# A change to a kernel

A Trainium2 kernel in Tile. Each change is traced through the code before it is run; then its result is given, and at the end why.

## The inputs

From the reference program:

~~~python
D_MODEL = 2048
BATCH = 1
SEQ = 256
DEPTH = 1
PLE_DIM = 256
N_HEADS = 16
HEAD_DIM = 128
D_ATTN = N_HEADS * HEAD_DIM
D_RNN = ((4 * D_MODEL // 3 + 255) // 256) * 256
N_RNN_BLOCKS = 16
RNN_BLOCK = D_RNN // N_RNN_BLOCKS
CONV_WIDTH = 4
LRU_C = 8.0
D_FF = ((8 * D_MODEL + 3 * 256 - 1) // (3 * 256)) * 256
Q_BLOCK = 128
EPS = 1e-6
IN_WIDTHS = (D_RNN, D_RNN, D_ATTN, D_ATTN, D_ATTN, D_MODEL, D_MODEL)
D_IN = sum(IN_WIDTHS)
IN_SPLIT_POINTS = tuple(int(v) for v in np.cumsum(IN_WIDTHS)[:-1])
DEPTH_2 = 2
D_MIX = D_MODEL
A_HEADS = 4
A_HEAD_DIM = 128
A_QK_HALF = A_HEAD_DIM // 2
D_A = A_HEADS * A_HEAD_DIM
B_HEADS = 8
B_HEAD_DIM = 128
D_B = B_HEADS * B_HEAD_DIM
DILATED_PATTERNS = ((128, 1), (512, 4), (2048, 16))
D_C = D_MIX - D_A - D_B
CONV_WIDTH_2 = 31
BLOCK = 128
N_BUCKETS = 32
MAX_DISTANCE = 2048
N_ATTN_HEADS = A_HEADS + B_HEADS
ALPHA = (2 * DEPTH_2) ** 0.25
BETA = (8 * DEPTH_2) ** -0.25
EPS_2 = 1e-5
D_IN_2 = sum(IN_SIZES)
def setup_inputs(seed=0):
    out = dict(first_inputs(seed))
    for name, value in second_inputs(seed + 1).items():
        if name != "x":
            out[name + "_2"] = value
    return out
def setup_inputs(seed=0):
    import zlib
    import numpy as np
    out = dict(_drawn_inputs(seed))
    spreads = {}
    factors = {'g_mix': 5.259,
     'b_rg_a': 8.0,
     'b_rg_x': 8.0,
     'q_gain': 8.0,
     'k_gain': 8.0,
     'g_ffn': 4.262,
     'g_ple': 27.907,
     'diff_lambda_2': 6.755,
     'diff_head_gain_2': 43.367,
     'conv_b_2': 8.0,
     'conv_ln_g_2': 41.856,
     'conv_ln_b_2': 38.124}
    for name, (base, spread) in spreads.items():
        noise = np.random.default_rng([zlib.crc32(name.encode()), seed]).standard_normal(out[name].shape)
        drawn = base * np.exp(spread * noise) if base else spread * noise
        out[name] = __import__('jax').numpy.asarray(drawn.astype(out[name].dtype))
    for name, factor in factors.items():
        out[name] = (out[name] * factor).astype(out[name].dtype)
    return out
~~~

## The kernel

This version passes the check below. Parts that the changes do not touch are left out, as marked.

~~~python
import math
from collections import deque
from contextlib import ExitStack
import numpy as np
import concourse.bass as bass
from concourse import mybir
from concourse._compat import with_exitstack
F32 = mybir.dt.float32
F32R = mybir.dt.float32r
AF = mybir.ActivationFunctionType
OP = mybir.AluOpType
AX = mybir.AxisListType
T = 256
D = 2048
KD = D // 128
D_RNN = 2816
KR = D_RNN // 128
RNN_BLOCK = 176
H1 = 16
D_FF = 5632
KF = D_FF // 128
EPS = 1e-6
EPS_2 = 1e-5
LRU_C = 8.0
DEPTH_2 = 2
A_H, B_H = 4, 8
TAPS = 31
ALPHA = (2 * DEPTH_2) ** 0.25
N_BUCKETS = 32
MAX_DISTANCE = 2048
NEG = -1e30
G = 8
LA = 3
N_CHUNKS = 7852
NT = -(-N_CHUNKS // G)
COL_XR, COL_GR, COL_Q, COL_K, COL_V, COL_GA, COL_GB = 0, 22, 44, 60, 76, 92, 108
C2_AQ, C2_AK, C2_AV, C2_AG = 0, 4, 8, 12
C2_BQ, C2_BK, C2_BV, C2_BG = 16, 24, 32, 40
C2_CU, C2_CGLU, C2_CG = 48, 52, 56
VW = 512
VEC = {}
def _vec_layout():
    at = 0
    for name, n in (
        ("g_mix", KD), ("conv_w", 4 * KR), ("conv_b", KR), ("b_rg_a", KR), ("b_rg_x", KR),
        ("lru_lambda", KR), ("q_gain", 1), ("k_gain", 1), ("g_ffn", KD), ("g_ple", KD),
        ("head_gain0", 1), ("head_gain1", 1), ("dw0", 4 * TAPS), ("dw1", 4 * TAPS),
        ("cb0", 4), ("cb1", 4), ("clg0", 4), ("clg1", 4), ("clb0", 4), ("clb1", 4),
        ("ln0", 2 * KD), ("ln1", 2 * KD), ("lam0", 256), ("lam1", 256),
    ):
        VEC[name] = (at, n)
        at += n
    return at
NV = _vec_layout()
def rg_span(m):
    lo = (m * 128) // RNN_BLOCK * RNN_BLOCK
    hi = min(((m * 128 + 127) // RNN_BLOCK + 1) * RNN_BLOCK, D_RNN)
    return range(lo // 128, (hi - 1) // 128 + 1)
@with_exitstack
def hybrid_kernel(ctx, tc, wst, xin, pin, vec, cst, relb, onehot, out, order):
    nc = tc.nc
    V, S, PE = nc.vector, nc.scalar, nc.tensor
    fix = ctx.enter_context(tc.tile_pool(name="fix", bufs=1))
    pool = ctx.enter_context(tc.tile_pool(name="pool", bufs=1))
    wp = ctx.enter_context(tc.tile_pool(name="wp", bufs=1))
    ps = ctx.enter_context(tc.tile_pool(name="ps", bufs=1, space=bass.MemoryType.PSUM))
    dram = ctx.enter_context(tc.tile_pool(name="dram", bufs=1, space=bass.MemoryType.DRAM))
    ctx.enter_context(tc.manual_schedule(engines={mybir.EngineType.PE}))
    SETS = {AF.Ln: "natural_log_exp_and_others", AF.Exp: "natural_log_exp_and_others",
            AF.Sigmoid: "sigmoid_and_others", AF.Tanh: "sigmoid_and_others",
            AF.Silu: "silu_and_others", AF.Sqrt: "sqrt_and_others",
            AF.Gelu_apprx_tanh: "gelu_apprx_tanh_and_others"}
    epoch = {"set": None, "ins": []}
    after = mybir.DependencyInfo(mybir.DependencyClass.NoSync, mybir.DependencyReason.DATA)
    def act(o, i, func, **kw):
        if func not in SETS:
            return S.activation(o, i, func, **kw)
        if SETS[func] != epoch["set"]:
            p = S.preload_act_table_set(SETS[func]).ins
            for q in epoch["ins"]:
                tc.add_manual_dep(p, q.name, after, reason="table order")
            epoch["set"], epoch["ins"] = SETS[func], [p]
        r = S.activation(o, i, func, **kw)
        tc.add_manual_dep(r.ins, epoch["ins"][0].name, after, reason="table order")
        epoch["ins"].append(r.ins)
        return r
    uid = [0]
    def nm(s):
        uid[0] += 1
        return f"{s}_{uid[0]}"
    def ct(dt=F32, cols=256):
        return pool.tile([128, cols], dt, name=nm("c"), tag="c", bufs=107)
    def wt(cols=384):
        return pool.tile([128, cols], F32, name=nm("w"), tag="w", bufs=11)
    def st(cols=2):
        return pool.tile([128, cols], F32, name=nm("s"), tag="s", bufs=24)
    def pm(cols=256):
        return ps.tile([128, cols], F32, name=nm("pm"), tag="mm", bufs=4)
    def pa(cols=512):
        return ps.tile([128, cols], F32, name=nm("pa"), tag="at", bufs=2)
    def pst(cols=512):
        return ps.tile([128, cols], F32, name=nm("pst"), tag="st", bufs=2)
    x = fix.tile([128, KD, T], F32, name="x")
    sv = fix.tile([128, NV], F32, name="sv")
    cs = fix.tile([128, 640], F32, name="cs")
    gm = fix.tile([128, KD], F32, name="gm")
# ... lines 107 to 110 left out
    onesD = fix.tile([128, 128], F32, name="onesD")
    ones5 = fix.tile([128, 128], F32, name="ones5")
    ones1 = fix.tile([128, 128], F32, name="ones1")
    negones = fix.tile([128, 128], F32, name="negones")
    e6 = fix.tile([128, 1], F32, name="e6")
    e5 = fix.tile([128, 1], F32, name="e5")
    one = fix.tile([128, 1], F32, name="one")
# ... lines 118 to 121 left out
    def vcol(name, j=0):
        at, n = VEC[name]
        assert j < n
        return sv[:, at + j:at + j + 1]
    hi_t, lo_t = {}, {}
    state = {"prep": LA + 1}
    def prep(t):
        raw = wp.tile([128, G * 128], F32, name=nm("raw"), tag="raw", bufs=LA + 2)
        nc.sync.dma_start(raw, wst[t])
        h = wp.tile([128, G * 128], F32R, name=nm("whi"), tag="whi", bufs=LA + 1)
        lo = wp.tile([128, G * 128], F32R, name=nm("wlo"), tag="wlo", bufs=LA + 1)
        n = 2 if t == 0 else 1
        for j in range(n):
            s = slice(j * G * 128 // n, (j + 1) * G * 128 // n)
            with tc.high_priority():
                act(h[:, s], raw[:, s], AF.Copy)
                V.tensor_tensor(lo[:, s], raw[:, s], h[:, s].bitcast(F32), op=OP.subtract)
        hi_t[t], lo_t[t] = h, lo
    def wnext(key, kr, mc, n=1):
        i = len(order)
        t, c = divmod(i, G)
        assert c + n <= G
        while state["prep"] <= min(t + LA, NT - 1):
            prep(state["prep"])
            state["prep"] += 1
        for j in range(n):
            order.append((key, kr, mc + j))
        for old in [o for o in hi_t if o < t]:
            del hi_t[old], lo_t[old]
        s = slice(c * 128, (c + n) * 128)
        return hi_t[t][:, s], lo_t[t][:, s]
    def mm3(o, w, a, first, last):
        wh, wl = w
        ah, al = a
        PE.matmul(o, wh, ah, start=first, stop=False)
        PE.matmul(o, wh, al, start=False, stop=False)
        PE.matmul(o, wl, ah, start=False, stop=last)
    sides = deque()
    def nothing():
        pass
    def side(n=1):
        for _ in range(n):
            if sides:
                sides.popleft()()
    def flush():
        while sides:
            sides.popleft()()
    def proj(key, mc, ops, krs=None, cols=256):
        o = pm(cols)
        krs = list(krs if krs is not None else range(len(ops)))
        for j, (kr, a) in enumerate(zip(krs, ops)):
            mm3(o, wnext(key, kr, mc), a, j == 0, j == len(ops) - 1)
        return o
    def proj4(keys, ops, cols=256, hooks={}):
        os = [pm(cols) for _ in keys]
        for kr, a in enumerate(ops):
            if kr in hooks:
                hooks[kr]()
            for o, (key, mc) in zip(os, keys):
                mm3(o, wnext(key, kr, mc), a, kr == 0, kr == len(ops) - 1)
        return os
    def vproj(key, mc, ops, scale_cols, sides_between=True):
        os = [pm(512) for _ in range(2)]
        for kr, (ah, al) in enumerate(ops):
            wh, wl = wnext(key, kr, mc, 4)
            first, last = kr == 0, kr == len(ops) - 1
            for b, o in enumerate(os):
                tb = slice(b * 128, (b + 1) * 128)
                PE.matmul(o, ah[:, tb], wh, start=first, stop=False)
                PE.matmul(o, ah[:, tb], wl, start=False, stop=False)
                PE.matmul(o, al[:, tb], wh, start=False, stop=last)
            if sides_between and kr % 4 == 3:
                side()
        v = []
        for b, o in enumerate(os):
            row = []
            for j in range(2):
                t = ct()
                src = o[:, j * 256:(j + 1) * 256]
                if scale_cols is None:
                    act(t, src, AF.Copy)
                else:
                    act(t, src, AF.Copy, scale=scale_cols[:, b:b + 1])
                row += [t[:, 0:128], t[:, 128:256]]
            v.append(row)
        return v
    def split(src):
        h, lo = ct(F32R), ct(F32R)
        act(h, src, AF.Copy)
        V.tensor_tensor(lo, src, h.bitcast(F32), op=OP.subtract)
        return h, lo
    def split_g(src, gcol):
        h, lo = ct(F32R), ct(F32R)
        act(h, src, AF.Copy, scale=gcol)
        V.scalar_tensor_tensor(lo, src, gcol, h.bitcast(F32), op0=OP.mult, op1=OP.subtract)
        return h, lo
    def rsqrt(ms, eps, mk):
        y0, s = mk(), mk()
        act(y0, ms, AF.Ln, bias=eps_t[eps])
        act(y0, y0, AF.Exp, scale=-0.5)
        epoch["ins"].append(act(s, y0, AF.Square).ins)
        V.scalar_tensor_tensor(s, ms, eps, s, op0=OP.add, op1=OP.mult)
        V.tensor_scalar(s, s, -0.5, 1.5, op0=OP.mult, op1=OP.add)
        V.tensor_tensor(y0, y0, s, op=OP.mult)
        return y0
    def add_sq(acc, src, first, E=V):
        if first:
            return act(acc, src, AF.Square)
        t = ct()
        r = act(t, src, AF.Square)
        E.tensor_tensor(acc, acc, t, op=OP.add)
        return r
    def rms_scale(acc):
        p = pst()
        PE.matmul(p[:, :256], onesD, acc, start=True, stop=True)
        return rsqrt(p[:, :256], EPS, ct)
    for t in range(KD // 2):
        if t <= LA:
            prep(t)
        nc.sync.dma_start(x[:, 2 * t:2 * t + 2], xin[:, 2 * t:2 * t + 2])
    ops, acc = [], ct()
    for k in range(KD):
        h, lo = ct(F32R), ct(F32R)
        V.tensor_scalar(h, x[:, k], gm[:, k:k + 1], None, op0=OP.mult)
        behind = V.scalar_tensor_tensor(lo, x[:, k], gm[:, k:k + 1], h.bitcast(F32), op0=OP.mult, op1=OP.subtract)
        ops.append((h, lo))
        with tc.high_priority():
            behind_s = add_sq(acc, x[:, k], k == 0, nc.gpsimd)
    rr = {}
    def late_loads():
        nc.sync.dma_start(sv, vec)
        nc.sync.dma_start(cs, cst[:, :640])
    def token_scale():
        rr["R"] = rms_scale(acc)
        pc = pst()
        for b in range(2):
            PE.matmul(pc[:, 2 * b:2 * b + 2], acc[:, b * 128:(b + 1) * 128], onesD[:, 0:2], start=True, stop=True)
        rr["Rc"] = rsqrt(pc[:, 0:4:2], EPS, st)
    first4 = proj4([("w_in", COL_XR), ("w_in", COL_GR), ("w_in", COL_XR + 1), ("w_in", COL_GR + 1)], ops,
                   hooks={3: late_loads, 13: token_scale})
    R, Rc = rr["R"], rr["Rc"]
    sp = pool.tile([128, KR], F32, name="sp")
    cneg = pool.tile([128, KR], F32, name="cneg")
    cpos = pool.tile([128, KR], F32, name="cpos")
# ... lines 266 to 270 left out
    qscale = pool.tile([128, 1], F32, name="qscale")
# ... lines 272 to 276 left out
    V.tensor_tensor(sp, sp, cpos, op=OP.add)
    V.tensor_scalar(cneg, sp, -LRU_C, None, op0=OP.mult)
    V.tensor_scalar(cpos, sp, LRU_C, None, op0=OP.mult)
    nlams, gcols = [], []
    for layer in range(DEPTH_2):
        lam_init = 0.8 - 0.6 * math.exp(-0.3 * layer)
        nlam, gcol = fix.tile([128, 1], F32, name=f"nlam{layer}"), fix.tile([128, 1], F32, name=f"gcol{layer}")
# ... lines 284 to 289 left out
        V.tensor_tensor(nlam, ls[:, 1:2], ls[:, 0:1], op=OP.subtract)
        V.tensor_scalar(nlam, nlam, -lam_init, None, op0=OP.add)
        V.tensor_scalar(gcol, vcol(f"head_gain{layer}"), 1.0 - lam_init, None, op0=OP.mult)
        nlams.append(nlam)
        gcols.append(gcol)
    stack.close()
    xc, xcs, gr, rt, it, yr = {}, {}, {}, {}, {}, {}
    def xr_job(m):
        o = first4[2 * m] if m < 2 else proj("w_in", COL_XR + m, ops)
        pad = wt(259)
        V.memset(pad[:, 0:3], 0.0)
        with tc.high_priority():
            V.tensor_tensor(pad[:, 3:259], o, R, op=OP.mult)
        c = ct()
        V.tensor_scalar(c, pad[:, 0:256], vcol("conv_w", m), vcol("conv_b", m), op0=OP.mult, op1=OP.add)
        for k in range(1, 4):
            V.scalar_tensor_tensor(c, pad[:, k:k + 256], vcol("conv_w", k * KR + m), c, op0=OP.mult, op1=OP.add)
        xc[m], xcs[m] = c, split(c)
    def gr_job(m):
        o = first4[2 * m + 1] if m < 2 else proj("w_in", COL_GR + m, ops)
        gr[m] = ct()
        with tc.high_priority():
            V.tensor_tensor(gr[m], o, R, op=OP.mult)
    def rg_job(m):
        span = rg_span(m)
        for key, d, b in (("rg_a", rt, "b_rg_a"), ("rg_x", it, "b_rg_x")):
            o = proj(key, m, [xcs[k] for k in span], span)
            d[m] = ct()
            with tc.high_priority():
                act(d[m], o, AF.Copy)
        for k in [k for k in xcs if all(k not in rg_span(mm) for mm in range(m + 1, KR))]:
            del xcs[k]
    at = {}
    def lru(ms):
        tt = {}
        def sig(ms):
            for m in ms:
                act(rt[m], rt[m], AF.Sigmoid, bias=vcol("b_rg_a", m))
                act(it[m], it[m], AF.Sigmoid, bias=vcol("b_rg_x", m))
        def tanh():
            for m in ms:
                tt[m] = ct()
                act(tt[m], rt[m], AF.Tanh, scale=cpos[:, m:m + 1])
                V.tensor_tensor(it[m], it[m], xc.pop(m), op=OP.mult)
        def decay():
            for m in ms:
                act(rt[m], rt[m], AF.Exp, scale=cneg[:, m:m + 1])
                s = ct()
                act(s, rt[m], AF.Square)
                V.scalar_tensor_tensor(tt[m], s, 1.0, tt[m], op0=OP.add, op1=OP.mult)
        def gelu():
            for m in ms:
                act(gr[m], gr[m], AF.Gelu_apprx_tanh)
        def root():
            for m in ms:
                act(tt[m], tt[m], AF.Sqrt)
                V.tensor_tensor(it[m], it[m], tt[m], op=OP.mult)
        def scan(ms):
            for m in ms:
                V.tensor_tensor_scan(tt[m], rt[m], it[m], initial=0.0, op0=OP.mult, op1=OP.add)
                V.tensor_tensor(gr[m], gr[m], tt[m], op=OP.mult)
                yr[m] = split(gr[m])
                del gr[m], rt[m], it[m], tt[m]
        h = (len(ms) + 1) // 2
        sides.extend([lambda: sig(ms[:h]), lambda: sig(ms[h:]), tanh, decay, gelu, root,
                      lambda: scan(ms[:h]), lambda: scan(ms[h:])])
    ready, batch = 0, []
    for m in range(KR):
# ... lines 358 to 361 left out
        while ready < KR and rg_span(ready)[-1] <= m - (m < KR - 1):
            rg_job(ready)
            side()
            batch.append(ready)
            ready += 1
            if len(batch) == 4 or ready == KR:
                lru(tuple(batch))
                batch = []
    assert ready == KR
    gates = {}
    def gate_job(m, col):
        o = proj("w_in", col + m, ops)
        t = ct()
        with tc.high_priority():
            V.tensor_tensor(t, o, R, op=OP.mult)
        gates[m] = t
    for m in range(KD):
        gate_job(m, COL_GA)
        side()
    flush()
    for m in range(KD):
        act(gates[m], gates[m], AF.Sigmoid)
    yrl = [yr.pop(m) for m in range(KR)]
    for m in range(KD):
        o = proj("w_rnn_out", m, yrl)
        V.tensor_tensor(gates[m], o, gates[m], op=OP.mult)
    mixr = dict(gates)
    gates.clear()
    del yrl
    def head_norm(src, gcol):
        s = ct()
        act(s, src, AF.Square)
        p = pst()
        PE.matmul(p[:, :256], ones1, s, start=True, stop=True)
        return p
    def head_job(col, gcol):
        o = proj("w_in", col, ops)
        q = ct()
        with tc.high_priority():
            V.tensor_tensor(q, o, R, op=OP.mult)
        s = ct()
        act(s, q, AF.Square)
        def fin():
            p = pst()
            PE.matmul(p[:, :256], ones1, s, start=True, stop=True)
            r = rsqrt(p[:, :256], EPS, ct)
            V.scalar_tensor_tensor(q, q, gcol, r, op0=OP.mult, op1=OP.mult)
        return q, fin
    yo = {}
    def stick_stages(h, q, k, v0, v1):
        d = {}
        def s1():
            p = pa()
            PE.matmul(p[:, 0:256], k[:, 0:128], q, start=True, stop=True)
            PE.matmul(p[:, 256:384], k[:, 128:256], q[:, 128:256], start=True, stop=True)
            z, t = wt(), wt()
            V.tensor_tensor(z, p[:, :384], maskneg, op=OP.add)
            act(t, z, AF.Abs)
            act(t, t, AF.Exp, scale=-1.0)
            act(t, t, AF.Ln, bias=one)
            V.scalar_tensor_tensor(t, z, 0.0, t, op0=OP.max, op1=OP.add)
            d["z"], d["t"] = z, t
        def s2():
            p = pa()
            t, z = d["t"], d["z"]
            PE.matmul(p[:, 0:256], negtri, t[:, 0:256], start=True, stop=False)
            PE.matmul(p[:, 128:256], negones, t[:, 256:384], start=False, stop=True)
            PE.matmul(p[:, 256:384], negtri, t[:, 256:384], start=True, stop=True)
            V.tensor_tensor(z, p[:, :384], z, op=OP.add)
            act(z, z, AF.Exp)
        def s3():
            p = pa()
            w = d["z"]
            PE.matmul(p[:, 0:256], v0, w[:, 0:256], start=True, stop=False)
            PE.matmul(p[:, 128:256], v1, w[:, 256:384], start=False, stop=True)
            yo[h] = split(p[:, 0:256])
            d.clear()
        return s1, s2, s3
    def interleave(stages):
        n = len(stages)
        k = len(stages[0])
        def step(i):
            for j in range(k - 1, -1, -1):
                if 0 <= i - 2 * j < n:
                    stages[i - 2 * j][j]()
        return [lambda i=i: step(i) for i in range(n + 2 * (k - 1))]
    for g in range(4):
        qs, ks = [], []
        late = []
        for lst, col, gc in ((qs, COL_Q, qscale), (ks, COL_K, vcol("k_gain"))):
            for j in range(4):
                q, fin = head_job(col + 4 * g + j, gc)
                lst.append(q)
                side()
                late.append(fin)
                if len(late) > 1:
                    late.pop(0)()
        v = vproj("w_in", COL_V + 4 * g, ops, Rc)
        late.pop(0)()
        flush()
        sides.extend(interleave([stick_stages(4 * g + j, qs[j], ks[j], v[0][j], v[1][j]) for j in range(4)]))
    del qs, ks, v, q, fin
    for m in range(KD):
        gate_job(m, COL_GB)
        side()
    flush()
    for m in range(KD):
        act(gates[m], gates[m], AF.Sigmoid)
    del ops
    yol = [yo.pop(h) for h in range(H1)]
    mix = []
    for m in range(KD):
        o = proj("w_attn_out", m, yol)
        V.tensor_tensor(gates[m], o, gates[m], op=OP.mult)
        V.tensor_tensor(gates[m], gates[m], mixr[m], op=OP.add)
        mix.append(split(gates[m]))
    gates.clear()
    mixr.clear()
    del yol
    ops = []
    acc = ct()
    for m in range(KD):
        o = proj("w_o", m, mix)
        V.tensor_tensor(x[:, m], o, x[:, m], op=OP.add)
        ops.append(split_g(x[:, m], vcol("g_ffn", m)))
        add_sq(acc, x[:, m], m == 0)
    del mix
    R = None
    bias = {}
    scratch = dram.tile([A_H + B_H, 128, 384], F32, name="scratch")
    rel_sb = pool.tile([N_BUCKETS, A_H + B_H], F32, name="rel_sb")
    nc.gpsimd.dma_start(rel_sb, relb)
    bt = {}
    def bias_load():
        oh = pool.tile([N_BUCKETS, 384], F32, name="oh", tag="w", bufs=11)
        nc.gpsimd.dma_start(oh, onehot)
        la, lb = wt(), wt()
        nc.gpsimd.dma_start(la, cst[:, 640:1024])
        nc.gpsimd.dma_start(lb, cst[:, 1024:1408])
        bt.update(oh=oh, la=la, lb=lb)
    def bias_rows(h):
        bt[h] = pool.tile([N_BUCKETS, 128], F32, name=nm("rb"), tag="c", bufs=107)
        V.tensor_copy(bt[h], rel_sb[:, h:h + 1].to_broadcast([N_BUCKETS, 128]))
    def bias_head(h):
        p = pa()
        PE.matmul(p[:, :384], bt.pop(h), bt["oh"], start=True, stop=True)
        r = wt()
        V.tensor_tensor(r, p[:, :384], bt["la" if h < A_H else "lb"], op=OP.add)
        nc.gpsimd.dma_start(scratch[h], r)
        bias[h] = ct()
        sc = scratch[h]
        nc.gpsimd.dma_start(bias[h], bass.AP(tensor=sc.tensor, offset=sc.offset + 127, ap=[[383, 128], [1, 256]]))
    sides.append(bias_load)
    sides.append(lambda: bias_rows(0))
    for h in range(A_H + B_H):
        sides.append(lambda h=h: (bias_rows(h + 1) if h + 1 < A_H + B_H else None, bias_head(h)))
    half = KF // 2
    for hf in range(2):
        hid = []
        for f in range(half):
            m = hf * half + f
            og = proj("w_ffn_gu", m, ops)
            ou = proj("w_ffn_gu", KF + m, ops) if R is None else None
            R = R if ou is None else rms_scale(acc)
            s = ct()
# ... lines 527 to 530 left out
            V.tensor_tensor(s, ou, s, op=OP.mult)
            hid.append(split(s))
        if hf:
            ops2, acc = [], ct()
            del ops
            psplit = []
            for k in range(2):
                t = ct()
                nc.gpsimd.dma_start(t, pin[:, k])
                psplit.append(split(t))
        for m in range(KD):
            o = proj("w_ffn_down", m, hid, range(hf * half, (hf + 1) * half))
            t = ct()
            V.tensor_tensor(t, o, R, op=OP.mult)
            V.tensor_tensor(x[:, m], x[:, m], t, op=OP.add)
            if hf:
                ops2.append(split_g(x[:, m], vcol("g_ple", m)))
                add_sq(acc, x[:, m], m == 0)
        del hid
    flush()
    bt.clear()
    ops = ops2
    del ops2
    pp = []
    for m in range(KD):
        o = proj("w_ple_proj", m, psplit)
        t = ct()
        act(t, o, AF.Copy)
        pp.append(t)
    R = rms_scale(acc)
    nops = []
    for m in range(KD):
        o = proj("w_ple_gate", m, ops)
        t = ct()
        V.tensor_tensor(t, o, R, op=OP.mult)
        act(t, t, AF.Sigmoid)
        V.tensor_tensor(t, t, pp[m], op=OP.mult)
        V.tensor_tensor(x[:, m], x[:, m], t, op=OP.add)
        nops.append(split(x[:, m]))
    ops = nops
    del nops, pp, psplit
    def softmax(p, h, scale):
        s = wt()
        b = bias[h]
        V.scalar_tensor_tensor(s[:, 0:256], p[:, 0:256], scale, b, op0=OP.mult, op1=OP.add)
        V.scalar_tensor_tensor(s[:, 256:384], p[:, 256:384], scale, b[:, 128:256], op0=OP.mult, op1=OP.add)
        mx, l = st(), st()
        V.reduce_max(mx[:, 0:1], s[:, 0:256], axis=AX.X)
        V.reduce_max(mx[:, 1:2], s[:, 256:384], axis=AX.X)
        V.tensor_scalar(mx, mx, -1.0, None, op0=OP.mult)
        act(s[:, 0:256], s[:, 0:256], AF.Exp, bias=mx[:, 0:1], accum_out=l[:, 0:1])
        act(s[:, 256:384], s[:, 256:384], AF.Exp, bias=mx[:, 1:2], accum_out=l[:, 1:2])
        V.reciprocal(l, l)
        return s, l
    def scale_rows(s, l):
        V.tensor_scalar(s[:, 0:256], s[:, 0:256], l[:, 0:1], None, op0=OP.mult)
        V.tensor_scalar(s[:, 256:384], s[:, 256:384], l[:, 1:2], None, op0=OP.mult)
    def scores(q, k, lo, hi):
        p = pa()
        PE.matmul(p[:, 0:256], q[lo:hi, 128:256], k[lo:hi, :], start=True, stop=True)
        PE.matmul(p[:, 256:384], q[lo:hi, 0:128], k[lo:hi, 0:128], start=True, stop=True)
        return p
    def transposed(s):
        p = pa()
        PE.transpose(p[:, 0:128], s[:, 256:384], ident)
        PE.transpose(p[:, 128:256], s[:, 0:128], ident)
        PE.transpose(p[:, 256:384], s[:, 128:256], ident)
        w = wt()
        act(w, p[:, :384], AF.Copy)
        return w
    def weighted(w, v0, v1):
        p = pa()
        PE.matmul(p[:, 0:256], v0, w[:, 0:256], start=True, stop=False)
        PE.matmul(p[:, 128:256], v1, w[:, 256:384], start=False, stop=True)
        return p[:, 0:256]
    def dil_stages(h, q, k, v0, v1, res):
        d = {}
        def s1():
            d["s"], l = softmax(scores(q, k, 0, 128), A_H + h, 128.0 ** -0.5)
            scale_rows(d["s"], l)
        def s2():
            d["w"] = transposed(d.pop("s"))
        def s3():
            o = weighted(d.pop("w"), v0, v1)
            t = ct()
            V.tensor_copy(t, o)
            res[h] = t
        return s1, s2, s3
    def diff_stages(h, q, k, v0, v1, nlam, gcol, res):
        d = {}
        def s1():
            d["a"], l = softmax(scores(q, k, 0, 64), h, 64.0 ** -0.5)
            scale_rows(d["a"], l)
        def s1b():
            s, l = softmax(scores(q, k, 64, 128), h, 64.0 ** -0.5)
            a = d["a"]
            V.tensor_tensor(l, l, nlam.to_broadcast([128, 2]), op=OP.mult)
            V.scalar_tensor_tensor(a[:, 0:256], s[:, 0:256], l[:, 0:1], a[:, 0:256], op0=OP.mult, op1=OP.add)
            V.scalar_tensor_tensor(a[:, 256:384], s[:, 256:384], l[:, 1:2], a[:, 256:384], op0=OP.mult, op1=OP.add)
        def s2():
            d["w"] = transposed(d.pop("a"))
        def s3():
            o = weighted(d.pop("w"), v0, v1)
            t, s = ct(), ct()
            act(t, o, AF.Copy)
            act(s, o, AF.Square)
            d["t"], d["s"] = t, s
        def s4():
            t = d.pop("t")
            p = pst()
            PE.matmul(p[:, :256], ones1, d.pop("s"), start=True, stop=True)
            r = rsqrt(p[:, :256], EPS_2, ct)
            V.scalar_tensor_tensor(t, t, gcol, r, op0=OP.mult, op1=OP.mult)
            res[h] = t
        return s1, s1b, s2, s3, s4
    for layer in range(DEPTH_2):
        W = f"w_in_2_{layer}"
# ... lines 648 to 650 left out
        dq = deque()
        def folded(o):
            wgb = st()
            t = ct()
            with tc.high_priority():
                V.tensor_copy(wgb, o[:, 256:258])
                V.tensor_scalar(wgb[:, 0:1], wgb[:, 0:1], -1.0, None, op0=OP.mult)
                V.scalar_tensor_tensor(t, ln["mean"], wgb[:, 0:1], o[:, 0:256], op0=OP.mult, op1=OP.add)
            V.tensor_tensor(t, t, ln["r"], op=OP.mult)
            return t, wgb[:, 1:2]
        def glu(c, u, g):
            s = ct()
            act(s, g[0], AF.Sigmoid, **({} if g[1] is None else {"bias": g[1]}))
            pad = wt(286)
            V.memset(pad[:, 0:30], 0.0)
            if u[1] is None:
                V.tensor_tensor(pad[:, 30:286], u[0], s, op=OP.mult)
            else:
                V.scalar_tensor_tensor(pad[:, 30:286], u[0], u[1], s, op0=OP.add, op1=OP.mult)
            hp.append(pad)
            a = ct()
            cacc.append(a)
            def tap(k):
                wcol = vcol(f"dw{layer}", 4 * k + c)
                if k == 0:
                    V.tensor_scalar(a, pad[:, 0:256], wcol, vcol(f"cb{layer}", c), op0=OP.mult, op1=OP.add)
                else:
                    V.scalar_tensor_tensor(a, pad[:, k:k + 256], wcol, a, op0=OP.mult, op1=OP.add)
            for k in range(TAPS):
                dq.append(lambda k=k: tap(k))
        def bg(n):
            for _ in range(n):
                if dq:
                    dq.popleft()()
        if layer:
            o4 = proj4([(W, C2_CU), (W, C2_CGLU), (W, C2_CU + 1), (W, C2_CGLU + 1)], dgs, 258, {2: stats})
            o4 = [folded(o) for o in o4]
            ops = []
            for c in range(4):
                if c > 1:
                    o4 += [folded(proj(W, col + c, dgs, cols=258)) for col in (C2_CU, C2_CGLU)]
                glu(c, o4[2 * c], o4[2 * c + 1])
                for m in range(4 * c, 4 * c + 4):
                    normed(m, nc.gpsimd if m % 2 else V)
                    ops.append(split(x[:, m]))
            del dgs, o4
        else:
            for c in range(4):
                glu(c, (proj(W, C2_CU + c, ops), None), (proj(W, C2_CGLU + c, ops), None))
        def plain(col):
            o = proj(W, col, ops)
            t = ct()
            with tc.high_priority():
                act(t, o, AF.Copy)
            return t
        aq, ak = [], []
        for lst, col in ((aq, C2_AQ), (ak, C2_AK)):
            for j in range(A_H):
                lst.append(plain(col + j))
                bg(4)
        av = vproj(W, C2_AV, ops, None)
        bg(16)
        res_a, res_b = {}, {}
        sides.extend(interleave([diff_stages(h, aq[h], ak[h], av[0][h], av[1][h], nlam, gcol, res_a) for h in range(A_H)]))
        del aq, ak, av
        cn = {}
        def conv_sum():
            s = ct()
            V.tensor_tensor(s, cacc[0], cacc[1], op=OP.add)
            V.tensor_tensor(s, s, cacc[2], op=OP.add)
            V.tensor_tensor(s, s, cacc[3], op=OP.add)
            cn["s"] = s
        def conv_center():
            p = pst()
            PE.matmul(p[:, :256], ones5, cn.pop("s"), start=True, stop=True)
            for c in range(4):
                V.tensor_tensor(cacc[c], cacc[c], p[:, :256], op=OP.subtract)
            q = ct()
            for c in range(4):
                add_sq(q, cacc[c], c == 0)
            cn["q"] = q
        def conv_norm():
            p = pst()
            PE.matmul(p[:, :256], ones5, cn.pop("q"), start=True, stop=True)
            r = rsqrt(p[:, :256], EPS_2, ct)
            for c in range(4):
                V.tensor_tensor(cacc[c], cacc[c], r, op=OP.mult)
        for g in range(2):
            bq, bk = [], []
            for lst, col in ((bq, C2_BQ), (bk, C2_BK)):
                for j in range(4):
                    lst.append(plain(col + 4 * g + j))
                    bg(5 if g == 0 else 4)
                    side()
            bv = vproj(W, C2_BV + 4 * g, ops, None)
            bg(16)
            assert not sides
            seq = interleave([dil_stages(4 * g + j, bq[j], bk[j], bv[0][j], bv[1][j], res_b) for j in range(4)])
            if g == 1:
                assert not dq
                hp.clear()
                conv_sum()
                seq.insert(3, conv_center)
                seq.insert(6, conv_norm)
            sides.extend(seq)
            del bq, bk, bv
        pre = {}
        for c in range(4):
            for name, col in (("cg", C2_CG), ("ag", C2_AG), ("bg", C2_BG)):
                pre[name, c] = plain(col + c)
                side()
        assert not sides
        flush()
        yops, sc = [], []
        def gated(key, kr, value):
            t = pre.pop(key)
            act(t, t, AF.Silu)
            V.tensor_tensor(t, value, t, op=OP.mult)
            yops.append((kr, split(t)))
        for h in range(4, B_H):
            o = proj(W, C2_BG + h, ops)
            if h == 4:
                for c in range(4):
                    act(cacc[c], cacc[c], AF.Silu, bias=vcol(f"clb{layer}", c), scale=vcol(f"clg{layer}", c))
                    sc.append(split(cacc[c]))
                late = []
            t = ct()
            act(t, o, AF.Silu)
            V.tensor_tensor(t, res_b.pop(h), t, op=OP.mult)
            late.append((4 + h, split(t)))
            gated(("ag", h - 4), h - 4, res_a.pop(h - 4))
            gated(("bg", h - 4), h, res_b.pop(h - 4))
        for c in range(4):
            gated(("cg", c), 12 + c, proj(f"conv_pw_2_{layer}", c, sc))
        yops += late
        del sc, late, t
        cacc.clear()
        del ops
        last = layer == DEPTH_2 - 1
        lnat = VEC[f"ln{layer}"][0]
        accd, accq = ct(), ct()
        shift = ct()
        krs = [kr for kr, _ in yops]
        yo2 = [a for _, a in yops]
        dgs = []
        def centred(m):
            if m == 0:
                V.tensor_copy(accd, x[:, 0])
                act(accq, x[:, 0], AF.Square)
            elif m < KD - 1:
                V.tensor_tensor(accd, accd, x[:, m], op=OP.add)
                add_sq(accq, x[:, m], False)
            if not last:
                h, lo = ct(F32R, 258), ct(F32R, 258)
                gb = sv[:, lnat + 2 * m:lnat + 2 * m + 2]
                act(h[:, 0:256], x[:, m], AF.Copy, scale=gb[:, 0:1])
                V.tensor_copy(h[:, 256:258], gb)
                V.scalar_tensor_tensor(lo[:, 0:256], x[:, m], gb[:, 0:1], h[:, 0:256].bitcast(F32),
                                       op0=OP.mult, op1=OP.subtract)
                V.tensor_tensor(lo[:, 256:258], gb, h[:, 256:258].bitcast(F32), op=OP.subtract)
                dgs.append((h, lo))
        for m in range(KD):
            o = proj(f"w_out_2_{layer}", m, yo2, krs)
            if m == 0:
                V.scalar_tensor_tensor(x[:, 0], x[:, 0], ALPHA, o, op0=OP.mult, op1=OP.add)
                continue
            if m == 1:
                p = pst()
                PE.matmul(p[:, :256], ones1, x[:, 0], start=True, stop=True)
                act(shift, p[:, :256], AF.Copy)
                V.tensor_tensor(x[:, 0], x[:, 0], shift, op=OP.subtract)
                centred(0)
# ... lines 823 to 829 left out
        ln = {}
        def stats():
            pd, pq = pst(), pst()
            PE.matmul(pd[:, 0:256], onesD, accd, start=True, stop=False)
            PE.matmul(pq[:, 0:256], onesD, accq, start=True, stop=False)
            PE.matmul(pd[:, 0:256], onesD, x[:, KD - 1], start=False, stop=True)
            PE.matmul(pq[:, 0:256], onesD, sq, start=False, stop=True)
            var, mean = ct(), ct()
            act(var, pd[:, 0:256], AF.Square)
            act(mean, pd[:, 0:256], AF.Copy)
            V.tensor_tensor(var, pq[:, 0:256], var, op=OP.subtract)
            ln["mean"], ln["r"] = mean, rsqrt(var, EPS_2, ct)
        def normed(m, E=V, E2=V):
            E.tensor_tensor(x[:, m], x[:, m], ln["mean"], op=OP.subtract)
            E2.tensor_tensor(x[:, m], x[:, m], ln["r"], op=OP.mult)
            act(x[:, m], x[:, m], AF.Identity, bias=sv[:, lnat + 2 * m + 1:lnat + 2 * m + 2],
                scale=sv[:, lnat + 2 * m:lnat + 2 * m + 1])
        if last:
            stats()
            for m in range(KD):
                E = nc.gpsimd if m % 4 == 3 else V
# ... lines 851 to 853 left out
def _bucket(d):
    d = np.maximum(d, 0)
    exact = N_BUCKETS // 2
    df = np.maximum(d, 1).astype(np.float64)
    large = exact + (np.log(df / exact) / math.log(MAX_DISTANCE / exact) * (N_BUCKETS - exact)).astype(np.int64)
    return np.where(d < exact, d, np.minimum(large, N_BUCKETS - 1))
# ... lines 860 to 875 left out
    def put(name, z):
        at, n = VEC[name]
        v[:, at:at + n] = np.asarray(z).reshape(n, 128).T
# ... lines 879 to 887 left out
        at, n = VEC[f"lam{i}"]
# ... lines 889 to 897 left out
    for key, name in (("rg_a", "w_rg_a"), ("rg_x", "w_rg_x")):
# ... lines 899 to 904 left out
    for i, (key, kr, mc) in enumerate(order):
        w[i // G, :, i % G] = mats[key][kr * 128:(kr + 1) * 128, mc * 128:(mc + 1) * 128]
    return w.reshape(NT, 128, G * 128)
def kernel(**inputs):
# ... lines 909 to 913 left out
    def ein(name, shape):
        return nc.dram_tensor(name, shape, F32, kind="ExternalInput").ap()
# ... lines 916 to 918 left out
    out = nc.dram_tensor("out_dram", (128, KD, T), F32, kind="ExternalOutput").ap()
# ... lines 920 to 937 left out
~~~

## The check

Each version is built for the chip and then run in the instruction-level simulator with its race detector on. The run must end, and the outputs must be finite and agree with the reference within bounds. A version can fail by a data race, a semaphore race, a deadlock, NaN or inf, wrong values, a read of memory that it has not written, or a refusal by the build. The simulator fills memory that was never written with NaN and refuses most reads of bytes that still belong to an earlier tile. Tile gives a tile its slot at its first write; tiles of one tag take their slots in the order in which the code first writes them, while other ready work may be reordered; a deadlock over slots is found when the kernel is built. The race detector takes semaphore waits and drains, with what follows from them, as order. Queue order serves between TensorE's matmuls and transposes, except in the row-tile case below; on another engine it does not order a compute instruction's write after an earlier compute instruction's read, whatever the distance. It also counts as data races, when nothing orders them, two engines on one PSUM bank and 32-partition quadrant, reads included; two matmuls from different row tiles of one tiling mode into one bank and quadrant; and two Pool instructions in which different Q7 cores both read or both write the same 16 partitions, the cores being counted from each operand's start partition. A wait on an engine's compute instruction covers its earlier compute instructions. Most reads of SBUF or PSUM bytes last written under another tensor's name are refused, padding included.

## Change 1, to the kernel above

~~~diff
--- before.py
+++ after.py
@@ -33,6 +33,7 @@
 LA = 3
 N_CHUNKS = 7852
 NT = -(-N_CHUNKS // G)
+NC, NP = 31, 40
 COL_XR, COL_GR, COL_Q, COL_K, COL_V, COL_GA, COL_GB = 0, 22, 44, 60, 76, 92, 108
 C2_AQ, C2_AK, C2_AV, C2_AG = 0, 4, 8, 12
 C2_BQ, C2_BK, C2_BV, C2_BG = 16, 24, 32, 40
@@ -88,8 +89,25 @@
     def nm(s):
         uid[0] += 1
         return f"{s}_{uid[0]}"
-    def ct(dt=F32, cols=256):
-        return pool.tile([128, cols], dt, name=nm("c"), tag="c", bufs=107)
+    def ct(cols=256):
+        return pool.tile([128, cols], F32, name=nm("c"), tag="c", bufs=NC)
+    def pair():
+        return pool.tile([128, 516], F32R, name=nm("p"), tag="p", bufs=NP)
+    def pair_ct():
+        t = pool.tile([128, 516], F32, name=nm("p"), tag="p", bufs=NP)
+        return t[:, 0:256], t[:, 256:512]
+    class Paired:
+        def __init__(self, n):
+            self.n, self.half = n, None
+        def __call__(self):
+            if self.half is not None:
+                t, self.half = self.half, None
+            elif self.n > 0:
+                t, self.half = pair_ct()
+                self.n -= 1
+            else:
+                t = ct()
+            return t
     def wt(cols=384):
         return pool.tile([128, cols], F32, name=nm("w"), tag="w", bufs=11)
     def st(cols=2):
@@ -152,10 +170,20 @@
         return hi_t[t][:, s], lo_t[t][:, s]
     def mm3(o, w, a, first, last):
         wh, wl = w
-        ah, al = a
-        PE.matmul(o, wh, ah, start=first, stop=False)
-        PE.matmul(o, wh, al, start=False, stop=False)
-        PE.matmul(o, wl, ah, start=False, stop=last)
+        PE.matmul(o[:, 0:512], wh, a[:, 0:512], start=first, stop=False)
+        PE.matmul(o[:, 0:256], wl, a[:, 0:256], start=False, stop=last)
+    def mm3_gb(o, w, a, first, last):
+        wh, wl = w
+        PE.matmul(o, wh, a[:, 0:258], start=first, stop=False)
+        PE.matmul(o, wh, a[:, 258:516], start=False, stop=False)
+        PE.matmul(o, wl, a[:, 0:258], start=False, stop=last)
+    def total(o, t=None):
+        if t is None:
+            t = ct()
+        with tc.high_priority():
+            act(t, o[:, 256:512], AF.Copy)
+            V.tensor_tensor(t, t, o[:, 0:256], op=OP.add)
+        return t
     sides = deque()
     def nothing():
         pass
@@ -166,30 +194,30 @@
     def flush():
         while sides:
             sides.popleft()()
-    def proj(key, mc, ops, krs=None, cols=256):
-        o = pm(cols)
+    def proj(key, mc, ops, krs=None, gb=False, t=None):
+        o = pm(258 if gb else 512)
         krs = list(krs if krs is not None else range(len(ops)))
         for j, (kr, a) in enumerate(zip(krs, ops)):
-            mm3(o, wnext(key, kr, mc), a, j == 0, j == len(ops) - 1)
-        return o
-    def proj4(keys, ops, cols=256, hooks={}):
-        os = [pm(cols) for _ in keys]
+            (mm3_gb if gb else mm3)(o, wnext(key, kr, mc), a, j == 0, j == len(ops) - 1)
+        return o if gb else total(o, t)
+    def proj4(keys, ops, gb=False, hooks={}):
+        os = [pm(258 if gb else 512) for _ in keys]
         for kr, a in enumerate(ops):
             if kr in hooks:
                 hooks[kr]()
             for o, (key, mc) in zip(os, keys):
-                mm3(o, wnext(key, kr, mc), a, kr == 0, kr == len(ops) - 1)
-        return os
+                (mm3_gb if gb else mm3)(o, wnext(key, kr, mc), a, kr == 0, kr == len(ops) - 1)
+        return os if gb else [total(o) for o in os]
     def vproj(key, mc, ops, scale_cols, sides_between=True):
         os = [pm(512) for _ in range(2)]
-        for kr, (ah, al) in enumerate(ops):
+        for kr, a in enumerate(ops):
             wh, wl = wnext(key, kr, mc, 4)
             first, last = kr == 0, kr == len(ops) - 1
             for b, o in enumerate(os):
                 tb = slice(b * 128, (b + 1) * 128)
-                PE.matmul(o, ah[:, tb], wh, start=first, stop=False)
-                PE.matmul(o, ah[:, tb], wl, start=False, stop=False)
-                PE.matmul(o, al[:, tb], wh, start=False, stop=last)
+                PE.matmul(o, a[:, tb], wh, start=first, stop=False)
+                PE.matmul(o, a[:, tb], wl, start=False, stop=False)
+                PE.matmul(o, a[:, 256 + b * 128:384 + b * 128], wh, start=False, stop=last)
             if sides_between and kr % 4 == 3:
                 side()
         v = []
@@ -206,15 +234,17 @@
             v.append(row)
         return v
     def split(src):
-        h, lo = ct(F32R), ct(F32R)
+        a = pair()
+        h, lo = a[:, 0:256], a[:, 256:512]
         act(h, src, AF.Copy)
         V.tensor_tensor(lo, src, h.bitcast(F32), op=OP.subtract)
-        return h, lo
+        return a
     def split_g(src, gcol):
-        h, lo = ct(F32R), ct(F32R)
+        a = pair()
+        h, lo = a[:, 0:256], a[:, 256:512]
         act(h, src, AF.Copy, scale=gcol)
         V.scalar_tensor_tensor(lo, src, gcol, h.bitcast(F32), op0=OP.mult, op1=OP.subtract)
-        return h, lo
+        return a
     def rsqrt(ms, eps, mk):
         y0, s = mk(), mk()
         act(y0, ms, AF.Ln, bias=eps_t[eps])
@@ -241,10 +271,11 @@
         nc.sync.dma_start(x[:, 2 * t:2 * t + 2], xin[:, 2 * t:2 * t + 2])
     ops, acc = [], ct()
     for k in range(KD):
-        h, lo = ct(F32R), ct(F32R)
+        a = pair()
+        h, lo = a[:, 0:256], a[:, 256:512]
         V.tensor_scalar(h, x[:, k], gm[:, k:k + 1], None, op0=OP.mult)
         behind = V.scalar_tensor_tensor(lo, x[:, k], gm[:, k:k + 1], h.bitcast(F32), op0=OP.mult, op1=OP.subtract)
-        ops.append((h, lo))
+        ops.append(a)
         with tc.high_priority():
             behind_s = add_sq(acc, x[:, k], k == 0, nc.gpsimd)
     rr = {}
@@ -305,18 +336,15 @@
         for k in range(1, 4):
             V.scalar_tensor_tensor(c, pad[:, k:k + 256], vcol("conv_w", k * KR + m), c, op0=OP.mult, op1=OP.add)
         xc[m], xcs[m] = c, split(c)
+    gr_tile = Paired(6)
     def gr_job(m):
-        o = first4[2 * m + 1] if m < 2 else proj("w_in", COL_GR + m, ops)
-        gr[m] = ct()
-        with tc.high_priority():
-            V.tensor_tensor(gr[m], o, R, op=OP.mult)
+        o = first4[2 * m + 1] if m < 2 else proj("w_in", COL_GR + m, ops, t=gr_tile())
+        gr[m] = o
+        V.tensor_tensor(gr[m], o, R, op=OP.mult)
     def rg_job(m):
         span = rg_span(m)
         for key, d, b in (("rg_a", rt, "b_rg_a"), ("rg_x", it, "b_rg_x")):
-            o = proj(key, m, [xcs[k] for k in span], span)
-            d[m] = ct()
-            with tc.high_priority():
-                act(d[m], o, AF.Copy)
+            d[m] = proj(key, m, [xcs[k] for k in span], span)
         for k in [k for k in xcs if all(k not in rg_span(mm) for mm in range(m + 1, KR))]:
             del xcs[k]
     at = {}
@@ -369,23 +397,23 @@
                 batch = []
     assert ready == KR
     gates = {}
-    def gate_job(m, col):
-        o = proj("w_in", col + m, ops)
-        t = ct()
+    def gate_job(m, col, t=None):
+        o = proj("w_in", col + m, ops, t=t)
         with tc.high_priority():
-            V.tensor_tensor(t, o, R, op=OP.mult)
-        gates[m] = t
+            V.tensor_tensor(o, o, R, op=OP.mult)
+        gates[m] = o
     for m in range(KD):
         gate_job(m, COL_GA)
         side()
     flush()
     for m in range(KD):
         act(gates[m], gates[m], AF.Sigmoid)
+    mixr = {}
     yrl = [yr.pop(m) for m in range(KR)]
     for m in range(KD):
         o = proj("w_rnn_out", m, yrl)
-        V.tensor_tensor(gates[m], o, gates[m], op=OP.mult)
-    mixr = dict(gates)
+        V.tensor_tensor(o, o, gates[m], op=OP.mult)
+        mixr[m] = o
     gates.clear()
     del yrl
     def head_norm(src, gcol):
@@ -395,10 +423,8 @@
         PE.matmul(p[:, :256], ones1, s, start=True, stop=True)
         return p
     def head_job(col, gcol):
-        o = proj("w_in", col, ops)
-        q = ct()
-        with tc.high_priority():
-            V.tensor_tensor(q, o, R, op=OP.mult)
+        q = proj("w_in", col, ops)
+        V.tensor_tensor(q, q, R, op=OP.mult)
         s = ct()
         act(s, q, AF.Square)
         def fin():
@@ -461,8 +487,9 @@
         flush()
         sides.extend(interleave([stick_stages(4 * g + j, qs[j], ks[j], v[0][j], v[1][j]) for j in range(4)]))
     del qs, ks, v, q, fin
+    gate_tile = Paired(3)
     for m in range(KD):
-        gate_job(m, COL_GB)
+        gate_job(m, COL_GB, gate_tile())
         side()
     flush()
     for m in range(KD):
@@ -500,7 +527,7 @@
         nc.gpsimd.dma_start(lb, cst[:, 1024:1408])
         bt.update(oh=oh, la=la, lb=lb)
     def bias_rows(h):
-        bt[h] = pool.tile([N_BUCKETS, 128], F32, name=nm("rb"), tag="c", bufs=107)
+        bt[h] = pool.tile([N_BUCKETS, 128], F32, name=nm("rb"), tag="c", bufs=NC)
         V.tensor_copy(bt[h], rel_sb[:, h:h + 1].to_broadcast([N_BUCKETS, 128]))
     def bias_head(h):
         p = pa()
@@ -551,12 +578,9 @@
     bt.clear()
     ops = ops2
     del ops2
-    pp = []
+    pp, pp_tile = [], Paired(4)
     for m in range(KD):
-        o = proj("w_ple_proj", m, psplit)
-        t = ct()
-        act(t, o, AF.Copy)
-        pp.append(t)
+        pp.append(proj("w_ple_proj", m, psplit, t=pp_tile()))
     R = rms_scale(acc)
     nops = []
     for m in range(KD):
@@ -603,7 +627,7 @@
         PE.matmul(p[:, 0:256], v0, w[:, 0:256], start=True, stop=False)
         PE.matmul(p[:, 128:256], v1, w[:, 256:384], start=False, stop=True)
         return p[:, 0:256]
-    def dil_stages(h, q, k, v0, v1, res):
+    def dil_stages(h, q, k, v0, v1, res, res_tile):
         d = {}
         def s1():
             d["s"], l = softmax(scores(q, k, 0, 128), A_H + h, 128.0 ** -0.5)
@@ -612,9 +636,8 @@
             d["w"] = transposed(d.pop("s"))
         def s3():
             o = weighted(d.pop("w"), v0, v1)
-            t = ct()
-            V.tensor_copy(t, o)
-            res[h] = t
+            res[h] = res_tile()
+            V.tensor_copy(res[h], o)
         return s1, s2, s3
     def diff_stages(h, q, k, v0, v1, nlam, gcol, res):
         d = {}
@@ -683,12 +706,12 @@
                 if dq:
                     dq.popleft()()
         if layer:
-            o4 = proj4([(W, C2_CU), (W, C2_CGLU), (W, C2_CU + 1), (W, C2_CGLU + 1)], dgs, 258, {2: stats})
+            o4 = proj4([(W, C2_CU), (W, C2_CGLU), (W, C2_CU + 1), (W, C2_CGLU + 1)], dgs, True, {2: stats})
             o4 = [folded(o) for o in o4]
             ops = []
             for c in range(4):
                 if c > 1:
-                    o4 += [folded(proj(W, col + c, dgs, cols=258)) for col in (C2_CU, C2_CGLU)]
+                    o4 += [folded(proj(W, col + c, dgs, gb=True)) for col in (C2_CU, C2_CGLU)]
                 glu(c, o4[2 * c], o4[2 * c + 1])
                 for m in range(4 * c, 4 * c + 4):
                     normed(m, nc.gpsimd if m % 2 else V)
@@ -697,12 +720,8 @@
         else:
             for c in range(4):
                 glu(c, (proj(W, C2_CU + c, ops), None), (proj(W, C2_CGLU + c, ops), None))
-        def plain(col):
-            o = proj(W, col, ops)
-            t = ct()
-            with tc.high_priority():
-                act(t, o, AF.Copy)
-            return t
+        def plain(col, t=None):
+            return proj(W, col, ops, t=t)
         aq, ak = [], []
         for lst, col in ((aq, C2_AQ), (ak, C2_AK)):
             for j in range(A_H):
@@ -710,7 +729,7 @@
                 bg(4)
         av = vproj(W, C2_AV, ops, None)
         bg(16)
-        res_a, res_b = {}, {}
+        res_a, res_b, res_tile = {}, {}, Paired(4)
         sides.extend(interleave([diff_stages(h, aq[h], ak[h], av[0][h], av[1][h], nlam, gcol, res_a) for h in range(A_H)]))
         del aq, ak, av
         cn = {}
@@ -745,7 +764,7 @@
             bv = vproj(W, C2_BV + 4 * g, ops, None)
             bg(16)
             assert not sides
-            seq = interleave([dil_stages(4 * g + j, bq[j], bk[j], bv[0][j], bv[1][j], res_b) for j in range(4)])
+            seq = interleave([dil_stages(4 * g + j, bq[j], bk[j], bv[0][j], bv[1][j], res_b, res_tile) for j in range(4)])
             if g == 1:
                 assert not dq
                 hp.clear()
@@ -754,10 +773,10 @@
                 seq.insert(6, conv_norm)
             sides.extend(seq)
             del bq, bk, bv
-        pre = {}
+        pre, pre_tile = {}, Paired(6)
         for c in range(4):
             for name, col in (("cg", C2_CG), ("ag", C2_AG), ("bg", C2_BG)):
-                pre[name, c] = plain(col + c)
+                pre[name, c] = plain(col + c, pre_tile())
                 side()
         assert not sides
         flush()
@@ -801,14 +820,15 @@
                 V.tensor_tensor(accd, accd, x[:, m], op=OP.add)
                 add_sq(accq, x[:, m], False)
             if not last:
-                h, lo = ct(F32R, 258), ct(F32R, 258)
+                a = pair()
+                h, lo = a[:, 0:258], a[:, 258:516]
                 gb = sv[:, lnat + 2 * m:lnat + 2 * m + 2]
                 act(h[:, 0:256], x[:, m], AF.Copy, scale=gb[:, 0:1])
                 V.tensor_copy(h[:, 256:258], gb)
                 V.scalar_tensor_tensor(lo[:, 0:256], x[:, m], gb[:, 0:1], h[:, 0:256].bitcast(F32),
                                        op0=OP.mult, op1=OP.subtract)
                 V.tensor_tensor(lo[:, 256:258], gb, h[:, 256:258].bitcast(F32), op=OP.subtract)
-                dgs.append((h, lo))
+                dgs.append(a)
         for m in range(KD):
             o = proj(f"w_out_2_{layer}", m, yo2, krs)
             if m == 0:
~~~

### Trace

1. Hunks in diff order.
- `NC, NP = 31, 40`: slot counts. Tag "c" drops from 107 slots to 31 of 1024 B; a new tag "p" has 40 slots of 516 words (2064 B).
- `pair`, `pair_ct`, `Paired`: "p" tiles, either one hi/lo operand or two fp32 halves.
- `mm3`: two matmuls into a 512-column bank. `mm3_gb`: the old three, 258 wide.
- `total`: ACT copies columns 256:512, then DVE adds 0:256.
- `proj`, `proj4`, `vproj`, `split`, `split_g` and the first `ops` loop: same data, one tile.
- `gr_job`, `rg_job`, `gate_job`, `mixr`, `head_job`, `pp`, `plain`, `pre`: results now come from `total`, some placed in halves; `dil_stages` copies its result into halves.
- `centred`: 258+258 layout.

2. Is `mm3` the same sum? On the first kr, `o[:, 0:512]` with start clears the bank's bits and writes wh·ah | wh·al. Then `wl` adds wl·ah on 0:256, whose bits are set. Middle and last kr add to both halves. No second start occurs. The Trainium skill's PSUM page gives exactly this rule and says `last_mm` has no observable effect on hardware, so on the chip the missing stop on 256:512 changes nothing. 512 fp32 columns are 2048 B, one bank, and a 512-wide moving operand is legal. `total` returns the old three-term sum.

3. `total`: does it race in the bank? ACT reads o and writes t. DVE reads t and o, so the read after write on t orders the two engines. DVE has one PSUM input. The next user of the slot waits for both. Closed.

4. Bytes never written? `split` fills 0:512 and `mm3` and `vproj` read at most 511 (`256 + b*128:384 + b*128`, for b=1 384:512). `centred` writes 0:256, 256:258, 258:514 and 514:516; `mm3_gb` reads 0:258 and 258:516. Only `dgs` goes through `gb=True`. Each `pair_ct` half is written by `total` or `tensor_copy` before use. Printed `ct` calls carry no dtype any more. Closed.

5. Space. Old c, each slot padded to 32 B: 107×1056 = 112992. New c+p: 31744+83200 = 114944, growth 1952 B. The rest, padded likewise: raw/whi/wlo 20480+16384+16384, w 16896, s 768, x 16384, sv 1076×4 = 4304, padded 4320, cs 2560, gm 64, four ones 2048, sp/cneg/cpos 288, rel_sb 64, about 256 for single columns. The sum is about 211840 against the skill's roughly 208 KiB. Some 1,000 B remain. Left-out allocations (lines 107 to 121 and the closed `stack`) are unseen, so this is close but shows no overflow.

6. Slots of "p". Release has to follow last access, since `first4` held all four "mm" slots in the passing code and was never dropped in printed lines.
- RNN loop: `ops` 16, `xcs` at most 5 (at m=20: 16..20), `yr` up to 16 there, so about 37; after the loop 16+22 = 38. The six `gr` pairs go as scans finish.
- GB: 16+16+3 = 35. Attention out: 16 `yo`+3+16 = 35.
- FFN: 16+22 = 38. Second down: 22 `hid`+2 `psplit`+16 `ops2` = 40, exactly full.
- Layer gating: 16 `ops`+4 `res_b`+6 `pre`+4 `sc` = 30. With h=4..7 adding three each and pairs (4,5), (0,1), (6,7), (2,3) and two `pre` pairs freed, the top is about 37. `dgs`+`yops` = 32.
None exceeds 40.

7. Slots of "c", RNN part. The loop lines 358-361 are left out, so side pacing is partly unseen. Taking two sides per m plus one per `rg_job`: m=8 about 25, m=20 about 27. Into GA at m=4: gates 5, xc 2, tt 4, rt/it 12, gr 6, R 1 = 30, then `scan` frees eight. Fits under that pacing.

8. "c", first attention. Start of group 1: mixr 16, R, old q/k 8, v 4 = 29. q0 and its square give 31, then `s1` of head 0 frees two. At the end of a group: 16+1+8+4+one square = 30; the last `fin` frees the square at its matmul and takes y0 and s: 31. Exactly full, no more. GB starts at 29; six gates go to "p" while q/k/v drain.

9. "c", layer 0. Bias 12 stays. A `cacc` tile takes its slot at tap 0, so at taps 0, 31, 62, 93. During the g=0 `vproj` 88 taps are done: three tiles. At side step 9: 12+3+8+2 av+t0,t1,t2,s2 = 29, plus the two of `rsqrt`: 31. After bv: 12+3+8+4 `res_a`+4 = 31. Then `bg(16)` runs tap 93, the fourth `cacc`: 32. Does this block for ever?

10. Follow it. That first write and later "c" writes wait. PE goes on in its order: proj for the g=1 bq0 into a free "mm" bank, then `scores` of head 0 into "at", reading bq0 and bk0, already written. These need no "c" slot. That is their last access, so two slots return: one for `cacc[3]`, one for bq0. `scores(1)` likewise follows the bq1 matmuls. The softmax uses w and s slots and other ready work may pass the waiting tap. No cycle.

11. The g=1 end: 12+4+4+8 = 28, bv makes 32, `conv_sum` 33. PE next runs cg0, whose total goes to a "p" half, then `scores(0)` frees two: the fourth bv tile and the sum get slots. Two "mm" banks at most are held by `vproj`, so cg0 has a third. By `conv_center` six have returned. No cycle here either. Layer 1 repeats this with biases dying early. PLE: 12+8 pp+R+o+t = 23.

12. In-place writes: `V.tensor_tensor(o, o, R)` and `q, q, R` are elementwise with identical operands, and `gates[m]` in rnn_out is only read. Halves of one pair are disjoint bytes. Legal and ordered by Tile.

13. Weighing. No wrong value, race or unwritten read was found. The riskiest new access is the first write of the fourth `cacc` tile at 32 demanded slots of 31; `PE.matmul(p[:, 0:256], q[lo:hi, 128:256], k[lo:hi, :], ...)` of the next side, with its companion matmul, closes it by releasing bq0 and bk0. Remaining doubt is a slot deadlock first, then space. The forecast is a pass.

Verdict before the run: it passes the check (chance of passing: 75 in 100).

### Result

The version passed the check.

## Why change 1 passed

A near version deadlocked:

~~~text
DeadlockException: Deadlock detected!
Tile p_839_4662 (needed by I-4726, InstActivation from kernel.py::78) is waiting for a slot of tag 'p' of pool 'pool' (bufs=40); all of that tag's slots are held by p_14_125, p_15_129, p_17_135, p_19_141, p_21_147, p_23_153, p_259_1397, p_25_159, p_260_1402, p_269_1456, p_270_1461, p_27_165, p_29_171, p_31_177, p_33_183, p_35_189, p_366_1968, p_367_1973, p_379_2037, p_37_195, p_380_2042, p_39_201, p_41_207, p_43_213, p_483_2621, p_484_2626, p_492_2661, p_493_2666, p_599_3237, p_600_3242, p_608_3277, p_609_3282, p_702_3790, p_703_3795, p_712_3849, p_713_3854, p_774_4230, p_783_4284, p_800_4402, [cut]
[cut]
~~~

From that version to this one:

~~~diff
--- before.py
+++ after.py
@@ -398,6 +398,6 @@
     assert ready == KR
     gates = {}
-    def gate_job(m, col):
-        o = proj("w_in", col + m, ops)
+    def gate_job(m, col, t=None):
+        o = proj("w_in", col + m, ops, t=t)
         with tc.high_priority():
             V.tensor_tensor(o, o, R, op=OP.mult)
@@ -409,8 +409,8 @@
     for m in range(KD):
         act(gates[m], gates[m], AF.Sigmoid)
-    mix_tile, mixr = Paired(5), {}
+    mixr = {}
     yrl = [yr.pop(m) for m in range(KR)]
     for m in range(KD):
-        o = proj("w_rnn_out", m, yrl, t=mix_tile())
+        o = proj("w_rnn_out", m, yrl)
         V.tensor_tensor(o, o, gates[m], op=OP.mult)
         mixr[m] = o
@@ -488,6 +488,7 @@
         sides.extend(interleave([stick_stages(4 * g + j, qs[j], ks[j], v[0][j], v[1][j]) for j in range(4)]))
     del qs, ks, v, q, fin
+    gate_tile = Paired(3)
     for m in range(KD):
-        gate_job(m, COL_GB)
+        gate_job(m, COL_GB, gate_tile())
         side()
     flush()
@@ -627,5 +628,5 @@
         PE.matmul(p[:, 128:256], v1, w[:, 256:384], start=False, stop=True)
         return p[:, 0:256]
-    def dil_stages(h, q, k, v0, v1, res):
+    def dil_stages(h, q, k, v0, v1, res, res_tile):
         d = {}
         def s1():
@@ -636,7 +637,6 @@
         def s3():
             o = weighted(d.pop("w"), v0, v1)
-            t = ct()
-            V.tensor_copy(t, o)
-            res[h] = t
+            res[h] = res_tile()
+            V.tensor_copy(res[h], o)
         return s1, s2, s3
     def diff_stages(h, q, k, v0, v1, nlam, gcol, res):
@@ -730,5 +730,5 @@
         av = vproj(W, C2_AV, ops, None)
         bg(16)
-        res_a, res_b = {}, {}
+        res_a, res_b, res_tile = {}, {}, Paired(4)
         sides.extend(interleave([diff_stages(h, aq[h], ak[h], av[0][h], av[1][h], nlam, gcol, res_a) for h in range(A_H)]))
         del aq, ak, av
@@ -765,5 +765,5 @@
             bg(16)
             assert not sides
-            seq = interleave([dil_stages(4 * g + j, bq[j], bk[j], bv[0][j], bv[1][j], res_b) for j in range(4)])
+            seq = interleave([dil_stages(4 * g + j, bq[j], bk[j], bv[0][j], bv[1][j], res_b, res_tile) for j in range(4)])
             if g == 1:
                 assert not dq
~~~

The place that decides is tag "p" at `w_rnn_out`: 16 `ops` pairs, needed again by later projections, plus 22 `yr` pairs make 38 of 40 slots. Every `proj("w_rnn_out", m, yrl)` reads all 22 pairs, so none is released before the last m. What keeps it right is `o = proj("w_rnn_out", m, yrl)` without `t`: `total` writes a "c" tile. In "c", `gates[m]` goes after its multiply as `mixr[m]` arrives, so gates and results together need about 17 slots plus R, of 31.

The near version passed `t=mix_tile()` from `Paired(5)`. The first two pairs fill 40 slots; the third, at m=4, must wait for `yr`. Its `total` cannot read out its bank, the four "mm" banks fill, and PE never reaches the last `w_rnn_out` matmul that would free them.

The message fits: 39 holders are printed, 16 from p_14 to p_43, 22 from p_259 to p_783, then p_800. p_839, needed by an InstActivation as in `total`, is the third mix pair: after p_800, the first, m=0 to 3 name four banks, eleven `prep` calls of three tiles each and the second pair, 38 names, so the next is 839. The fortieth name is cut. The deciding rule comes from code and message: a tag has `bufs` slots, and a slot returns only after its tile's last access. The build found that deadlock, so it gave no program for a chip. The passing version itself was not run on a chip.

The trace in hindsight. The forecast was right. Step 6 decided it: its "16+22 = 38" is the load that left two slots in the near version, and its FFN count of 40 recomputes as 22+2+16, as an upper bound: the sixteenth `ops2` pair is written only after the last `w_ffn_down` matmul has read `hid`, so at most 39 are held before that. Steps 8 to 11 also recount: 31 in attention, 32 at tap 93, 33 at `conv_sum`, the last two released by `scores`. Step 5 adds to about 211840 bytes. Step 7 rested on left-out loop lines and assumed side pacing, and step 5 on unseen allocations; the pass settles both doubts for this build. The "c" count inside `w_rnn_out`, about 18, was never made.

To carry over. When a change moves results into a slot-limited tag, add the tiles of that tag that the loop reads on every trip, and those held for later reads (here `ops`), to the results written before its last trip, and compare with `bufs`. Operands read on every trip return no slot until the last one.
